# A change to a kernel

A Trainium2 kernel in raw Bass. Each change is traced through the code before it is run; then its result is given, and at the end why.

## The inputs

From the reference program:

~~~python
D_MODEL = 1024
BATCH = 1
SEQ = 512
DEPTH = 1
MIX_WIDTH = D_MODEL
CONV_WIDTH = MIX_WIDTH // 2
CONV_GROUPS = 8
CONV_K = 3
MLSTM_HEADS = 4
MLSTM_V_DIM = (MIX_WIDTH - CONV_WIDTH) // MLSTM_HEADS
MLSTM_QK_DIM = MLSTM_V_DIM // 2
CHUNK = 128
D_FF = 2816
FFN_RESIDUAL_SCALE = 0.5
EPS = 1e-6
NEG_INF = -1e30
IN_SIZES = (CONV_WIDTH, CONV_WIDTH, CONV_WIDTH,
            MLSTM_HEADS * MLSTM_QK_DIM, MLSTM_HEADS * MLSTM_QK_DIM,
            MLSTM_HEADS * MLSTM_V_DIM, MLSTM_HEADS * MLSTM_V_DIM,
            2 * MLSTM_HEADS, 2 * MLSTM_HEADS)
W_IN_COLS = sum(IN_SIZES)
N_HEADS = 16
HEAD_DIM = D_MODEL // N_HEADS
D_ATTN = N_HEADS * HEAD_DIM
BLOCK_Q = 128
SB_SCALE = HEAD_DIM ** -0.5
POOL_WINDOWS = (2, 4, 8, 16)
N_POOL_GROUPS = len(POOL_WINDOWS)
D_POOL = D_MODEL
POOL_GROUP_DIM = D_POOL // N_POOL_GROUPS
SPLITS = (D_ATTN, D_ATTN, D_ATTN, D_ATTN, D_POOL, D_POOL, D_MODEL, D_MODEL)
IN_COLS = sum(SPLITS)
_drawn_inputs = setup_inputs
def setup_inputs(seed=0):
    out = dict(first_inputs(seed))
    for name, value in second_inputs(seed + 1).items():
        if name != "x":
            out[name + "_2"] = value
    return out
def setup_inputs(seed=0):
    import zlib
    import numpy as np
    out = dict(_drawn_inputs(seed))
    spreads = {}
    factors = {'conv_b': 4.475,
     'gate_i_bias': 8.0,
     'mlstm_norm': 3.189,
     'norm_ffn2_post': 3.614,
     'norm_gain_2': 8.0,
     'b_ada_2': 8.0,
     'pool_scale_2': 8.0}
    for name, (base, spread) in spreads.items():
        noise = np.random.default_rng([zlib.crc32(name.encode()), seed]).standard_normal(out[name].shape)
        drawn = base * np.exp(spread * noise) if base else spread * noise
        out[name] = __import__('jax').numpy.asarray(drawn.astype(out[name].dtype))
    for name, factor in factors.items():
        out[name] = (out[name] * factor).astype(out[name].dtype)
    return out
~~~

## The kernel

This version passes the check below. Parts that the changes do not touch are left out, as marked.

~~~python
import concourse.bass as bass
from concourse import mybir
from contextlib import ExitStack
fp32 = mybir.dt.float32
f32r = mybir.dt.float32r
bf16 = mybir.dt.bfloat16
ALU = mybir.AluOpType
ACT = mybir.ActivationFunctionType
P = 128
T = 512
TB = T // P
D = 1024
KD = D // P
FF = 2816
KF = FF // P
SLOT = 2048
# ... lines 17 to 22 stand in the diff
CONV = 512
QO, KO, VO, OO, GO = 3 * CONV, 3 * CONV + 256, 3 * CONV + 512, 3 * CONV + 1024, 3 * CONV + 1536
# ... lines 25 to 27 left out
NFI = 2 * FF // CB
NFO = KF // 2
S_F1I = 0
S_F1O = S_F1I + NFI
S_MIX = S_F1O + NFO
S_MO = S_MIX + 12
S_F2I = S_MO + 4
S_F2O = S_F2I + NFI
S_ATT = S_F2O + NFO
S_POOL = S_ATT + 2 * PAIRS
S_FIN = S_POOL + 9
S_OUT = S_FIN + 16
S_END = S_OUT + 4
# ... lines 41 to 57 left out
        self.engine, self.sem, self.base, self.n, self.i, self.per = engine, sem, 0, 0, None, 0
# ... lines 59 to 63 left out
    def link(self, instruction):
        self.n += 1
        at = self.base + self.n
        if self.i is not None:
            at = self.i * self.per + at
        instruction.then_inc(self.sem, 1)
        self.engine.wait_ge(self.sem, at)
def program(nc, a, out):
    with ExitStack() as ctx:
        keep = ctx
        def sb(name, shape, dt=fp32, where=None):
            return (where or keep).enter_context(nc.sbuf_tensor(name, shape, dt))
        def sem(name):
            return ctx.enter_context(nc.semaphore(name))
        xT = sb("xT", [P, KD, T])
        ah = sb("ah", [P, KD, T], f32r)
        al = sb("al", [P, KD, T], f32r)
        raw = [sb(f"raw{i}", [P, SLOT]) for i in range(2)]
        wh = [sb(f"wh{i}", [P, SLOT], f32r) for i in range(2)]
# ... lines 83 to 88 stand in the diff
        maskF = sb("maskF", [P, P])
        maskB = sb("maskB", [P, P])
        identb = sb("identb", [P, P], bf16)
        maskS = sb("maskS", [P, P], bf16)
        zero1 = sb("zero1", [P, 1])
        par_rows = sb("par_rows", [P, P])
        par = sb("par", [P, P])
# ... lines 96 to 98 left out
        mod = sb("mod", [P, 24])
        gmod = sb("gmod", [P, KD])
        cT = sb("cT", [P, TB, 64])
        invc = sb("invc", [P, 4, 16])
        h7 = sb("h7", [P, T])
# ... lines 104 to 109 stand in the diff
            ada = sb("ada", [P, 3 * D], where=phase)
        with ExitStack() as phase:
            xtok = sb("xtok", [P, TB, D], where=phase)
# ... lines 113 to 118 stand in the diff
            Nm = sb("Nm", [P, 4, T], where=phase)
            mrow = sb("mrow", [64, T], where=phase)
            erow = sb("erow", [64, T], where=phase)
# ... lines 122 to 124 left out
            kS = sb("kS", [P, T], where=phase)
            cgS = sb("cgS", [P, 2, T], where=phase)
            ux = sb("ux", [P, 2, T + 2], where=phase)
# ... lines 128 to 139 stand in the diff
            gah = sb("gah", [P, KD, T], f32r, where=phase)
            gal = sb("gal", [P, KD, T], f32r, where=phase)
            with ExitStack() as inner:
# ... lines 143 to 168 left out
        ps = ctx.enter_context(nc.psum_tensor("ps", [P, 8, T], fp32))
        raw_full = [sem(f"raw_full{i}") for i in range(2)]
        hi_done, lo_done = sem("hi_done"), sem("lo_done")
# ... lines 172 to 180 stand in the diff
        h7_done = sem("h7_done")
        sc_done, ada_in, ada_step, ada_mm, mod_done = sem("sc_done"), sem("ada_in"), sem("ada_step"), sem("ada_mm"), sem("mod_done")
        act_self, dve_self, pool_self = sem("act_self"), sem("dve_self"), sem("pool_self")
        gpad, gw_hi, gw_lo, gate_mm = sem("gpad"), sem("gw_hi"), sem("gw_lo"), sem("gate_mm")
        z_done, abs_done, ln_done, rows_done, erow_done = sem("z_done"), sem("abs_done"), sem("ln_done"), sem("rows_done"), sem("erow_done")
# ... lines 186 to 189 left out
        y_done = sem("y_done")
        att_init = sem("att_init")
        q_mm, sig_done, w_done, t_mm, thi_done, tlo_done = sem("q_mm"), sem("sig_done"), sem("w_done"), sem("t_mm"), sem("thi_done"), sem("tlo_done")
        v_mm, vhi_done, vlo_done, pv_mm, ga_done, gah_done, gal_done = sem("v_mm"), sem("vhi_done"), sem("vlo_done"), sem("pv_mm"), sem("ga_done"), sem("gah_done"), sem("gal_done")
        qe_done, ke_done, ve_done, sz_done, zs_done = sem("qe_done"), sem("ke_done"), sem("ve_done"), sem("sz_done"), sem("zs_done")
# ... lines 195 to 201 stand in the diff
        col, n_par = {}, 0
        for name, rows in vectors:
            col[name] = n_par
            n_par += rows
        def pcol(name, k):
            return par[:, col[name] + k:col[name] + k + 1]
# ... lines 208 to 224 left out
        def _(sp):
# ... lines 226 to 234 left out
            def ffn(base_in, w_in, base_out, w_out):
                with sp.Fori(0, NFI // 2) as i:
                    gate, up = sp.snap(i * CB), sp.snap(i * CB + FF)
                    sp.wait_ge(lo_done, i * 2 + max(base_in - 1, 0))
                    load(base_in, w_in[:, :, bass.ds(gate, CB)])
                    sp.wait_ge(lo_done, i * 2 + base_in)
                    load(base_in + 1, w_in[:, :, bass.ds(up, CB)])
                with sp.Fori(0, NFO // 2) as i:
                    chunk = [sp.snap(i * 4), sp.snap(i * 4 + 2)]
                    for j in range(2):
                        sp.wait_ge(lo_done, i * 2 + (base_out + j - 1))
                        load(base_out + j, w_out[:, bass.ds(chunk[j], 2), :])
                sp.wait_ge(lo_done, base_out + NFO - 2)
                load(base_out + NFO - 1, w_out[:, 2 * (NFO - 1):2 * NFO, :])
# ... lines 249 to 275 left out
            with sp.Fori(1, 5) as c:
                at = [sp.snap(c * CB + (c0 - CB)) for c0 in (6 * D, 0, 7 * D, 0)]
                for j, w in enumerate((WHI, WBA, WHI, WBB)):
                    sp.wait_ge(lo_done, c * 4 + (S_FIN + j - 5))
                    load(S_FIN + j, w[:, :, bass.ds(at[j], CB)])
# ... lines 281 to 290 stand in the diff
            landed[n] = landed.get(n - 2, 0) + 16 * (2 if n in double else 1)
        @block.gpsimd
        def _(pool):
            chain = Chain(pool, pool_self)
# ... lines 295 to 314 left out
            with pool.Fori(0, 3 * KD) as j:
# ... lines 316 to 321 left out
                chain.link(nc.gpsimd.tensor_tensor(ada_raw[:, 0:2, :], ada_raw[:, 0:2, :], ada_raw[:, 2:4, :], ALU.add))
                nc.gpsimd.tensor_tensor(ada[:, bass.ds(j * P, P)], ada_raw[:, 0, :], ada_raw[:, 1, :],
                                        ALU.add).then_inc(ada_step, 1)
# ... lines 325 to 331 stand in the diff
            nc.gpsimd.memset(gl[:].bitcast(fp32), 0.0).then_inc(gpad, 1)
            pool.wait_ge(slot_used, S_ATT)
# ... lines 334 to 345 left out
        for s in MSLOTS:
# ... lines 347 to 353 stand in the diff
        def _(act):
            chain = Chain(act, act_self)
            at = 0
            for name, rows in vectors:
                act.dma_start(par_rows[at:at + rows, :], flat(a[name]).rearrange("(r p) -> r p", p=P)).then_inc(par_in, 16)
# ... lines 359 to 366 left out
            def hi(n, i=0):
                step = landed[n] - landed[n - 2] if n >= 2 else 16
                act.wait_ge(raw_full[n % 2], i * step + landed[n])
# ... lines 370 to 414 stand in the diff
                        unit(j + 2, i)
# ... lines 416 to 434 stand in the diff
                act.wait_ge(wk_mm, work[0])
                source = ps[:, 4 + (work[0] - 1) % 2, :]
                nc.scalar.activation(target, source if view is None else view(source), ACT.Copy, scale=scale).then_inc(wk_free, 1)
            n_slot = 0
            for step in MIXER:
# ... lines 440 to 493 left out
                elif kind == "hn":
# ... lines 495 to 499 left out
                    nc.scalar.activation(tt[:, h, :], tt[:, h, :], ACT.Sqrt).then_inc(hsr_done, 1)
            act.wait_ge(slot_used, S_MO)
# ... lines 502 to 514 stand in the diff
                if kind == "Q":
# ... lines 516 to 521 left out
                elif kind == "V":
                    act.wait_ge(v_mm, r + 1)
                    act.wait_ge(pv_mm, r * 2)
                    bank = ps[:, 6, :].rearrange("p (b d) -> p b d", d=P)
# ... lines 526 to 606 left out
            for j in range(4):
                act.wait_ge(mg_done, j + 1)
# ... lines 609 to 674 stand in the diff
                        unit(j + 2, i)
# ... lines 676 to 694 stand in the diff
                last = nc.vector.tensor_tensor(gl[:, :, cols], gw[:, :, HEADS * q:HEADS * q + HEADS],
# ... lines 696 to 701 stand in the diff
                if kind == "slot":
                    p, what = step[1:]
                    b = 2 * (n_slot % 2)
                    lo(S_MIX + n_slot + 2)
                    n_slot += 1
                    if what == "hc":
# ... lines 708 to 711 left out
                        for tap in (1, 0, 2):
# ... lines 713 to 718 left out
                            chain.link(last)
                    elif what == "bg":
                        dve.wait_ge(slot_used, S_MIX + n_slot)
# ... lines 722 to 728 stand in the diff
                elif kind == "rows":
                    dve.wait_ge(z_done, 1)
                    nc.vector.scalar_tensor_tensor(lrow, zrow, -1.0, zrow, ALU.mult, ALU.min).then_inc(abs_done, 1)
# ... lines 732 to 769 left out
                elif kind == "hn":
# ... lines 771 to 777 left out
                    nc.vector.tensor_tensor(yT[:, 4 + head, :], dt_[:], sgo[:, h, :], ALU.mult).then_inc(y_done, 1)
            for j in range(4):
# ... lines 780 to 792 stand in the diff
                if kind == "Q":
# ... lines 794 to 800 left out
                elif kind == "V":
                    dve.wait_ge(vhi_done, r + 1)
                    bank = ps[:, 6, :].rearrange("p (b d) -> p b d", d=P)
# ... lines 804 to 895 left out
            with dve.Fori(0, 4) as c:
                for j in range(4):
# ... lines 898 to 905 left out
                    elif j == 3:
# ... lines 907 to 910 left out
                        nc.vector.tensor_tensor(mg[:, bass.ds(c * 2, 2), :], m1[:], m2[:], ALU.add).then_inc(mg_done, 1)
            for j in range(4):
                dve.wait_ge(rhi_done, R_OUT + j + 1)
                nc.vector.tensor_tensor(al[:, 2 * j:2 * j + 2, :], mg[:, 2 * j:2 * j + 2, :], ah[:, 2 * j:2 * j + 2, :].bitcast(fp32),
# ... lines 915 to 928 stand in the diff
                nc.tensor.matmul(bank, w[0], m[0], start=start, stop=False)
                nc.tensor.matmul(bank, w[0], m[1], start=False, stop=False)
# ... lines 931 to 945 stand in the diff
                pe.wait_ge(rlo_done, ready)
                for kk in range(2):
                    for c in blocks:
                        if kk == 0 and before:
                            before(c)
                        at = slice(kk * D + c * P, kk * D + (c + 1) * P)
# ... lines 952 to 1001 stand in the diff
                if work[0] > 2:
                    pe.wait_ge(wk_free, work[0] - 2)
                return ps[:, 4 + (work[0] - 1) % 2, :]
            n_slot = 0
            for step in MIXER:
                kind = step[0]
# ... lines 1008 to 1023 stand in the diff
                    for b in range(TB):
                        last = nc.tensor.transpose(bank[:, b * 64:(b + 1) * 64], crow[:, b * P:(b + 1) * P], ident[0:64, 0:64])
# ... lines 1026 to 1046 left out
                elif kind == "mm":
# ... lines 1048 to 1052 left out
                    order = range(TB) if d == 0 else range(TB - 1, -1, -1)
# ... lines 1054 to 1058 left out
                elif kind == "hn":
                    p, h = step[1:]
                    pe.wait_ge(hsq_done, 2 * p + h + 1)
# ... lines 1062 to 1074 stand in the diff
                    i = step[2]
                    idx, n = 4 * h + i, (i + 1) * P
# ... lines 1077 to 1080 left out
                    bank, d = ps[:, 4 + idx % 2, :], slice(DK * h, DK * h + DK)
# ... lines 1082 to 1109 left out
                def steps(k):
                    for step in ATT_STEPS.get(8 * j + k, []):
                        att_step(step, r)
# ... lines 1113 to 1145 left out
            with pe.Fori(0, 4) as c:
                for j, moving in enumerate(((ah, al), (gah, gal), (ah, al), (dh, dl))):
# ... lines 1148 to 1154 left out
                    if j == 3:
# ... lines 1156 to 1171 stand in the diff
    from concourse import mybir as m
# ... lines 1173 to 1182 left out
~~~

## The check

Each version is built for the chip and then run in the instruction-level simulator with its race detector on. The run must end, and the outputs must be finite and agree with the reference within bounds. A version can fail by a data race, a semaphore race, a deadlock, NaN or inf, wrong values, a read of memory that it has not written, or a refusal by the build. The simulator fills memory that was never written with NaN and refuses most reads of bytes that still belong to an earlier tile.

## Change 1, to the kernel above

~~~diff
--- before.py
+++ after.py
@@ -17,6 +17,7 @@
 CB = SLOT // KD
 EPS = 1e-6
 NEG = -1e30
+ORDER = [7, 6, 4, 0, 1, 2, 3, 5]
 HEADS = 4
 DK = 64
 DV = 128
@@ -83,6 +84,9 @@
         wl = [sb(f"wl{i}", [P, SLOT], f32r) for i in range(2)]
         sq = sb("sq", [P, 2, T])
         rstd = sb("rstd", [P, T])
+        r4 = sb("r4", [P, TB])
+        diag = sb("diag", [P, TB, P])
+        scrap = sb("scrap", [P, 4])
         tt = sb("tt", [P, 2, T])
         ident = sb("ident", [P, P])
         ones = sb("ones", [P, P])
@@ -104,6 +108,7 @@
         with ExitStack() as phase:
             hid = sb("hid", [P, KF, T], where=phase)
             sg = sb("sg", [P, 2, T], where=phase)
+            gt = sb("gt", [P, 2, T], where=phase)
             rh = sb("rh", [P, 2, 2, T], f32r, where=phase)
             rl = sb("rl", [P, 2, 2, T], f32r, where=phase)
             ada_raw = sb("ada_raw", [P, KD, P], where=phase)
@@ -113,6 +118,9 @@
         with ExitStack() as phase:
             outS = sb("outS", [P, TB, D], where=phase)
         with ExitStack() as phase:
+            with ExitStack() as inner:
+                gh = sb("gh", [P, KD, P], f32r, where=inner)
+                gl = sb("gl", [P, KD, P], f32r, where=inner)
             E = sb("E", [P, 2, TB, T], where=phase)
             Sx = sb("Sx", [P, TB, T], where=phase)
             Mb = sb("Mb", [P, 4, T], where=phase)
@@ -128,12 +136,8 @@
             ct = sb("ct", [P, 2, T], where=phase)
             sgo = sb("sgo", [P, 2, T], where=phase)
             hs = sb("hs", [P, 2, T], where=phase)
-            dg = sb("dg", [P, TB, P], where=phase)
-            with ExitStack() as inner:
-                gh = sb("gh", [P, KD, P], f32r, where=inner)
-                gl = sb("gl", [P, KD, P], f32r, where=inner)
             yT = sb("yT", [P, KD, T], where=phase)
-        dt_ = h7
+        dt_, dg = h7, diag
         zrow, lrow = E[:, 0, 0, :], E[:, 0, 1, :]
         frow, brow, crow = E[0:64, 0, 2, :], E[0:64, 0, 3, :], E[0:64, 1, 0, :]
         with ExitStack() as phase:
@@ -172,9 +176,12 @@
         slot_used = sem("slot_used")
         x_in, par_in = sem("x_in"), sem("par_in")
         const_done, par_cols, par_ready = sem("const_done"), sem("par_cols"), sem("par_ready")
-        xt_mm, xt_free = sem("xt_mm"), sem("xt_free")
+        xt_mm = sem("xt_mm")
         x_ready = sem("x_ready")
         sq_done, sum_acc, var_done, rstd_done = sem("sq_done"), sem("sum_acc"), sem("var_done"), sem("rstd_done")
+        diag_done, rb_done = sem("diag_done"), sem("rb_done")
+        bank_done = sem("bank_done")
+        gt_done, ut_done = sem("gt_done"), sem("ut_done")
         t_done, ah_done, a_ready = sem("t_done"), sem("ah_done"), sem("a_ready")
         silu_done, hid_ready = sem("silu_done"), sem("hid_ready")
         rhi_done, rlo_done = sem("rhi_done"), sem("rlo_done")
@@ -195,7 +202,7 @@
         u_in, zsig, zb_done, d_done, dhi_done, dlo_done = sem("u_in"), sem("zsig"), sem("zb_done"), sem("d_done"), sem("dhi_done"), sem("dlo_done")
         pw_mm, yb_t, ybh_done, ybl_done = sem("pw_mm"), sem("yb_t"), sem("ybh_done"), sem("ybl_done")
         sm_done, m_done, mg_done = sem("sm_done"), sem("m_done"), sem("mg_done")
-        ot_mm, ot_done, out_done = sem("ot_mm"), sem("ot_done"), sem("out_done")
+        ot_mm, ota_done, otv_done, out_done = sem("ot_mm"), sem("ota_done"), sem("otv_done"), sem("out_done")
         vectors = [("norm_ffn1_pre", 8), ("norm_ffn1_post", 8), ("norm_mix_pre", 8), ("norm_mix_post", 8),
                    ("norm_ffn2_pre", 8), ("norm_ffn2_post", 8), ("norm_gain_2", 8), ("final_gain_2", 8),
                    ("c_2", 8), ("b_ada_2", 24), ("pool_scale_2", 8), ("conv_w", 12), ("conv_b", 4), ("mlstm_norm", 4)]
@@ -281,10 +288,13 @@
             for j in range(4):
                 sp.wait_ge(lo_done, S_OUT + j - 1)
                 load(S_OUT + j, WHO[:, 2 * j:2 * j + 2, :])
-            sp.wait_ge(ot_done, KD)
-            for b in range(TB):
-                sp.dma_start(out[0, b * P:(b + 1) * P, :], outS[:, b, :]).then_inc(out_done, 16)
-            sp.wait_ge(out_done, 16 * TB)
+            view = out.rearrange("o (b p) c -> p (o b) c", p=P)
+            half = slice(0, D // 2), slice(D // 2, D)
+            sp.wait_ge(ota_done, 3)
+            sp.wait_ge(otv_done, 5)
+            for c in half:
+                sp.dma_start(view[:, :, c], outS[:, :, c]).then_inc(out_done, 16)
+            sp.wait_ge(out_done, 16 * 2)
         double = {S_MIX + j for j, s in enumerate(MSLOTS) if s[2] == "qk"} | set(range(S_ATT, S_POOL + 2))
         landed = {}
         for n in range(S_END):
@@ -325,7 +335,6 @@
                 pool.wait_ge(ada_step, j + 1)
             chain.leave(3 * KD)
             pool.wait_ge(slot_used, S_MIX)
-            pool.wait_ge(ada_mm, 1)
             nc.gpsimd.memset(gh[:].bitcast(fp32), 0.0)
             nc.gpsimd.memset(ux[:, :, 0:1], 0.0)
             nc.gpsimd.memset(ux[:, :, T + 1:T + 2], 0.0)
@@ -347,7 +356,11 @@
             tally[s[2] in DVE_EVAC] += 1
             evacuated.append((pf_dve if s[2] in DVE_EVAC else pf_act, tally[s[2] in DVE_EVAC]))
         R_F1, R_MO, R_F2, R_OUT = 0, NFO, NFO + 4, 2 * NFO + 4
-        LAST = [7, 0, 1, 2, 3, 4, 5, 6]
+        def whole(o, last, j):
+            return (bank_done, 7 * o + j + 1) if j < 7 else (slot_used, last + 1)
+        T_OF = {1: 0, 2: 1, 3: 2, 5: 3, 6: 4, 7: 5}
+        OUT_ORDER = ORDER[1:] + ORDER[:1]
+        OUT_ACT, OUT_DVE = [1, 4, 7], [0, 2, 3, 5, 6]
         def span(direction, b):
             return (b * P, T) if direction == 0 else (0, (b + 1) * P)
         @block.scalar
@@ -370,45 +383,59 @@
                 if n >= 2:
                     act.wait_ge(slot_used, i * 2 + (n - 1))
                 nc.scalar.activation(wh[n % 2][:], raw[n % 2][:], ACT.Copy).then_inc(hi_done, 1)
-            def squares(stage, ready, order=range(KD), banks=False):
-                for j, k in enumerate(order):
+            def squares(stage, ready, banks=False):
+                for j, k in enumerate(ORDER):
                     ready(j, k)
                     if 8 * stage + j >= 2:
                         act.wait_ge(sum_acc, 8 * stage + j - 1)
                     source = xT[:, k, :] if not banks else ps[:, k, :] if k < 7 else h7[:]
                     nc.scalar.activation(sq[:, j % 2, :], source, ACT.Square).then_inc(sq_done, 1)
+            def root(stage):
                 act.wait_ge(var_done, stage + 1)
-                nc.scalar.activation(rstd[:], rstd[:], ACT.Sqrt).then_inc(rstd_done, 1)
+                nc.scalar.activation(r4[:], r4[:], ACT.Sqrt).then_inc(rstd_done, 1)
+            def load_root(n):
+                nc.scalar.activation(scrap[:, n:n + 1], zero1[:], ACT.Sqrt)
             def pre_norm(stage, pre, x_stage, shift=False):
                 squares(stage, lambda j, k: act.wait_ge(x_ready, 8 * x_stage + j + 1))
-                for k in range(KD):
-                    act.wait_ge(t_done, 8 * stage + k + 1)
+                root(stage)
+                for j, k in enumerate(ORDER):
+                    act.wait_ge(t_done, 8 * T_OF[stage] + j + 1)
                     if shift:
-                        nc.scalar.activation(ah[:, k, :], tt[:, k % 2, :], ACT.Identity, bias=mod[:, k:k + 1]).then_inc(ah_done, 1)
+                        nc.scalar.activation(ah[:, k, :], tt[:, j % 2, :], ACT.Identity, bias=mod[:, k:k + 1]).then_inc(ah_done, 1)
                     else:
-                        nc.scalar.activation(ah[:, k, :], tt[:, k % 2, :], ACT.Copy).then_inc(ah_done, 1)
-            def post_norm(stage, last):
+                        nc.scalar.activation(ah[:, k, :], tt[:, j % 2, :], ACT.Copy).then_inc(ah_done, 1)
+            def scaled_hi(pre, x_stage, gain):
+                for j, k in enumerate(ORDER):
+                    act.wait_ge(x_ready, 8 * x_stage + j + 1)
+                    nc.scalar.activation(ah[:, k, :], xT[:, k, :], ACT.Copy, scale=pcol(gain, k)).then_inc(ah_done, 1)
+            def post_norm(stage, o, last):
+                load_root(o)
                 def ready(j, k):
-                    if j == 0:
-                        act.wait_ge(slot_used, last + 1)
                     if k == 7:
-                        act.wait_ge(h7_done, (stage + 1) // 2)
+                        act.wait_ge(h7_done, o + 1)
+                    else:
+                        act.wait_ge(*whole(o, last, j))
                 squares(stage, ready, banks=True)
-            def out_hi(first, j, source, target, ready):
-                ready()
-                nc.scalar.activation(target, source, ACT.Copy).then_inc(rhi_done, 1)
-            def ffn(f, base_in, base_out):
-                with act.Fori(0, NFI // 2) as i:
-                    hi(base_in + 2, i)
-                    act.wait_ge(hid_ready, i + f * NFO)
-                    nc.scalar.activation(sg[:], ps[:, 0:2, :], ACT.Silu).then_inc(silu_done, 1)
-                    hi(base_in + 3, i)
+                root(stage)
+            def ffn(f, stage, base_in, base_out):
                 def unit(j, i=0):
                     act.wait_ge(hid_ready, i * 2 + (f * NFO + j + 1))
-                    act.wait_ge(slot_used, i * 2 + (base_out + j - 1))
+                    if j >= 2:
+                        act.wait_ge(slot_used, i * 2 + (base_out + j - 1))
                     nc.scalar.activation(rh[:, j % 2, :, :], hid[:, bass.ds(i * 4 + 2 * j, 2), :], ACT.Copy).then_inc(rhi_done, 1)
-                unit(0)
-                unit(1)
+                def pair(i, units=()):
+                    hi(base_in + 2, i)
+                    if isinstance(i, int) and i == 0:
+                        root(stage)
+                    for j in units:
+                        unit(j)
+                    act.wait_ge(gt_done, i + (f * NFO + 1))
+                    nc.scalar.activation(sg[:], gt[:], ACT.Silu).then_inc(silu_done, 1)
+                    hi(base_in + 3, i)
+                pair(0)
+                with act.Fori(1, NFO - 1) as i:
+                    pair(i)
+                pair(NFO - 1, (0, 1))
                 with act.Fori(0, 4) as i:
                     for j in range(2):
                         hi(base_out + j + 2, i)
@@ -416,19 +443,22 @@
                 hi(base_out + 10)
                 unit(10)
                 hi(base_out + 11)
-                hi(base_out + 12)
             hi(0)
+            act.wait_ge(par_ready, 1)
+            scaled_hi(0, 0, "norm_ffn1_pre")
             hi(1)
-            act.wait_ge(par_ready, 1)
+            squares(0, lambda j, k: None)
             nc.scalar.activation(sc[:], par[:, col["c_2"]:col["c_2"] + KD], ACT.Silu).then_inc(sc_done, 1)
-            pre_norm(0, 0, 0)
-            ffn(0, S_F1I, S_F1O)
-            post_norm(1, S_MIX - 1)
+            act.wait_ge(const_done, 1)
+            load_root(3)
+            ffn(0, 0, S_F1I, S_F1O)
+            post_norm(1, 0, S_MIX - 1)
             act.wait_ge(gpad, 1)
             for q in range(4):
                 instruction = nc.scalar.activation(gh[:, :, 32 * q:32 * q + HEADS], gw[:, :, HEADS * q:HEADS * q + HEADS], ACT.Copy)
             instruction.then_inc(gw_hi, 1)
             pre_norm(2, 1, 1)
+            hi(S_MIX + 1)
             work = [0]
             def from_work(target, view=None, scale=1.0):
                 work[0] += 1
@@ -502,13 +532,16 @@
             for j in range(4):
                 act.wait_ge(pf_dve if j < 2 else y_done, 2 * (j + 1) if j < 2 else 2 * (j - 1))
                 nc.scalar.activation(ah[:, 2 * j:2 * j + 2, :], yT[:, 2 * j:2 * j + 2, :], ACT.Copy).then_inc(rhi_done, 1)
-            for j in range(4):
+            for j in range(3):
                 hi(S_MO + j + 2)
-            post_norm(3, S_F2I - 1)
-            pre_norm(4, 2, 2)
-            ffn(1, S_F2I, S_F2O)
-            post_norm(5, S_ATT - 1)
+            post_norm(3, 1, S_F2I - 1)
+            scaled_hi(2, 2, "norm_ffn2_pre")
+            hi(S_F2I + 1)
+            squares(4, lambda j, k: None)
+            ffn(1, 4, S_F2I, S_F2O)
+            post_norm(5, 2, S_ATT - 1)
             pre_norm(6, 3, 3, shift=True)
+            hi(S_ATT + 1)
             act.wait_ge(att_init, 1)
             def att_step(step, r):
                 kind, h = step[0], step[1] if len(step) > 1 else 0
@@ -609,66 +642,103 @@
                 nc.scalar.activation(ah[:, 2 * j:2 * j + 2, :], mg[:, 2 * j:2 * j + 2, :], ACT.Copy).then_inc(rhi_done, 1)
             for j in range(2):
                 hi(S_OUT + j + 2)
-            squares(7, lambda j, k: act.wait_ge(x_ready, 8 * 4 + j + 1), order=LAST)
-            for k in range(KD):
-                act.wait_ge(ot_mm, k + 1)
-                nc.scalar.activation(outS[:, :, k * P:(k + 1) * P], ps[:, 4 + k % 2, :].rearrange("p (b d) -> p b d", d=P),
-                                     ACT.Copy).then_inc(ot_done, 1)
+            load_root(3)
+            squares(7, lambda j, k: act.wait_ge(x_ready, 8 * 4 + j + 1))
+            root(7)
+            act.wait_ge(rstd_done, 8)
+            for n in OUT_ACT:
+                act.wait_ge(ot_mm, n + 1)
+                k = OUT_ORDER[n]
+                for b in range(TB):
+                    last = nc.scalar.activation(outS[:, b, k * P:(k + 1) * P], ps[:, k, b * P:(b + 1) * P], ACT.Copy, scale=r4[:, b:b + 1])
+                last.then_inc(ota_done, 1)
         @block.vector
         def _(dve):
             chain = Chain(dve, dve_self)
             def lo(n, i=0):
                 dve.wait_ge(hi_done, i * 2 + (n + 1))
                 nc.vector.tensor_tensor(wl[n % 2][:], raw[n % 2][:], wh[n % 2][:].bitcast(fp32), ALU.subtract).then_inc(lo_done, 1)
-            def variance(stage):
+            def variance(stage, bank, spread=True):
                 dve.wait_ge(sum_acc, 8 * stage + 8)
-                chain.link(nc.vector.tensor_scalar(rstd[:], ps[:, 7, :], 1.0 / D, EPS, ALU.mult, ALU.add))
-                nc.vector.reciprocal(rstd[:], rstd[:]).then_inc(var_done, 1)
+                chain.link(nc.vector.tensor_scalar(r4[:], ps[:, bank, 0:TB], 1.0 / D, EPS, ALU.mult, ALU.add))
+                nc.vector.reciprocal(r4[:], r4[:]).then_inc(var_done, 1)
                 dve.wait_ge(rstd_done, stage + 1)
+                if spread:
+                    nc.vector.tensor_tensor(diag[:], ident[:].unsqueeze(1).to_broadcast([P, TB, P]),
+                                            r4[:].unsqueeze(2).to_broadcast([P, TB, P]), ALU.mult).then_inc(diag_done, 1)
+                    dve.wait_ge(rb_done, stage + 1)
             def pre_norm(stage, pre, gain, shift=False):
-                variance(stage)
-                def scaled(k):
-                    if k >= 2:
-                        dve.wait_ge(a_ready, 8 * pre + k - 1)
-                    nc.vector.scalar_tensor_tensor(tt[:, k % 2, :], xT[:, k, :], gain(k), rstd[:], ALU.mult, ALU.mult).then_inc(t_done, 1)
+                variance(stage, 4)
+                def scaled(j):
+                    if j >= 2:
+                        dve.wait_ge(a_ready, 8 * pre + j - 1)
+                    k = ORDER[j]
+                    nc.vector.scalar_tensor_tensor(tt[:, j % 2, :], xT[:, k, :], gain(k), ps[:, 4, :], ALU.mult, ALU.mult).then_inc(t_done, 1)
                 scaled(0)
-                for k in range(KD):
-                    if k + 1 < KD:
-                        scaled(k + 1)
-                    dve.wait_ge(ah_done, 8 * pre + k + 1)
+                for j, k in enumerate(ORDER):
+                    if j + 1 < KD:
+                        scaled(j + 1)
+                    dve.wait_ge(ah_done, 8 * pre + j + 1)
                     if shift:
-                        nc.vector.scalar_tensor_tensor(al[:, k, :], tt[:, k % 2, :], mod[:, k:k + 1], ah[:, k, :].bitcast(fp32),
+                        nc.vector.scalar_tensor_tensor(al[:, k, :], tt[:, j % 2, :], mod[:, k:k + 1], ah[:, k, :].bitcast(fp32),
                                                        ALU.add, ALU.subtract).then_inc(a_ready, 1)
                     else:
-                        nc.vector.tensor_tensor(al[:, k, :], tt[:, k % 2, :], ah[:, k, :].bitcast(fp32), ALU.subtract).then_inc(a_ready, 1)
-            def post_norm(stage, last, gain, factor, x_stage):
-                dve.wait_ge(slot_used, last + 1)
+                        nc.vector.tensor_tensor(al[:, k, :], tt[:, j % 2, :], ah[:, k, :].bitcast(fp32), ALU.subtract).then_inc(a_ready, 1)
+            def scaled_lo(j, pre, gain):
+                k = ORDER[j]
+                dve.wait_ge(ah_done, 8 * pre + j + 1)
+                nc.vector.scalar_tensor_tensor(al[:, k, :], xT[:, k, :], pcol(gain, k), ah[:, k, :].bitcast(fp32),
+                                               ALU.mult, ALU.subtract).then_inc(a_ready, 1)
+            def post_norm(stage, o, last, gain, factor, x_stage, after=None):
+                dve.wait_ge(*whole(o, last, 0))
                 nc.vector.tensor_copy(h7[:], ps[:, 7, :]).then_inc(h7_done, 1)
-                variance(stage)
-                def scaled(k):
-                    if k >= 2:
-                        dve.wait_ge(x_ready, 8 * x_stage + k - 1)
-                    nc.vector.scalar_tensor_tensor(tt[:, k % 2, :], ps[:, k, :] if k < 7 else h7[:], pcol(gain, k), rstd[:],
+                variance(stage, 7)
+                chain.link(nc.vector.tensor_copy(rstd[:], ps[:, 7, :]))
+                def scaled(j):
+                    if j >= 2:
+                        dve.wait_ge(x_ready, 8 * x_stage + j - 1)
+                    k = ORDER[j]
+                    dve.wait_ge(*whole(o, last, j))
+                    nc.vector.scalar_tensor_tensor(tt[:, j % 2, :], ps[:, k, :] if k < 7 else h7[:], pcol(gain, k), rstd[:],
                                                    ALU.mult, ALU.mult).then_inc(t_done, 1)
                 scaled(0)
-                for k in range(KD):
-                    if k + 1 < KD:
-                        scaled(k + 1)
-                    dve.wait_ge(t_done, 8 * stage + k + 1)
-                    nc.vector.scalar_tensor_tensor(xT[:, k, :], tt[:, k % 2, :], factor, xT[:, k, :], ALU.mult, ALU.add).then_inc(x_ready, 1)
-            def ffn(f, base_in, base_out):
-                with dve.Fori(0, NFI // 2) as i:
-                    lo(base_in + 2, i)
-                    lo(base_in + 3, i)
-                    dve.wait_ge(silu_done, i + (f * NFO + 1))
-                    dve.wait_ge(slot_used, i * 2 + (base_in + 2))
-                    nc.vector.tensor_tensor(hid[:, bass.ds(i * 2, 2), :], sg[:], ps[:, 2:4, :], ALU.mult).then_inc(hid_ready, 1)
+                for j, k in enumerate(ORDER):
+                    if j + 1 < KD:
+                        scaled(j + 1)
+                    dve.wait_ge(t_done, 8 * T_OF[stage] + j + 1)
+                    nc.vector.scalar_tensor_tensor(xT[:, k, :], tt[:, j % 2, :], factor, xT[:, k, :], ALU.mult, ALU.add).then_inc(x_ready, 1)
+                    if after and j:
+                        after(j - 1)
+                if after:
+                    after(KD - 1)
+            def ffn(f, stage, base_in, base_out):
+                r2 = rstd[:].unsqueeze(1).to_broadcast([P, 2, T])
                 def unit(j, i=0):
                     dve.wait_ge(rhi_done, i * 2 + ((R_F1, R_F2)[f] + j + 1))
                     nc.vector.tensor_tensor(rl[:, j % 2, :, :], hid[:, bass.ds(i * 4 + 2 * j, 2), :],
                                             rh[:, j % 2, :, :].bitcast(fp32), ALU.subtract).then_inc(rlo_done, 1)
-                unit(0)
-                unit(1)
+                def pair(i, units=()):
+                    lo(base_in + 2, i)
+                    if isinstance(i, int) and i == 0:
+                        variance(stage, 4)
+                        chain.link(nc.vector.tensor_copy(rstd[:], ps[:, 4, :]))
+                    else:
+                        dve.wait_ge(hid_ready, i + f * NFO)
+                    dve.wait_ge(slot_used, i * 2 + (base_in + 1))
+                    gate = ps[:, 6:8, :] if isinstance(i, int) and i == 0 else ps[:, 0:2, :]
+                    nc.vector.tensor_tensor(gt[:], gate, r2, ALU.mult).then_inc(gt_done, 1)
+                    for j in units:
+                        unit(j)
+                    dve.wait_ge(silu_done, i + (f * NFO + 1))
+                    dve.wait_ge(slot_used, i * 2 + (base_in + 2))
+                    nc.vector.tensor_tensor(gt[:], sg[:], ps[:, 2:4, :], ALU.mult).then_inc(ut_done, 1)
+                    dve.wait_ge(ut_done, i + (f * NFO + 1))
+                    nc.vector.tensor_tensor(hid[:, bass.ds(i * 2, 2), :], gt[:], r2, ALU.mult).then_inc(hid_ready, 1)
+                    lo(base_in + 3, i)
+                pair(0)
+                with dve.Fori(1, NFO - 1) as i:
+                    pair(i)
+                pair(NFO - 1, (0, 1))
                 with dve.Fori(0, 4) as i:
                     for j in range(2):
                         lo(base_out + j + 2, i)
@@ -676,19 +746,19 @@
                 lo(base_out + 10)
                 unit(10)
                 lo(base_out + 11)
-                lo(base_out + 12)
             nc.vector.memset(gbias[:], 0.0).then_inc(par_cols, 1)
-            dve.wait_ge(xt_mm, 1)
+            for j, k in enumerate(ORDER):
+                dve.wait_ge(xt_mm, j + 1)
+                nc.vector.tensor_copy(xT[:, k, :], ps[:, j % 4, :]).then_inc(x_ready, 1)
+            dve.wait_ge(xt_mm, KD + 1)
             nc.vector.tensor_copy(par[:, 0:n_par], ps[:, 7, 0:n_par]).then_inc(par_ready, 1)
-            for k in range(KD):
-                dve.wait_ge(xt_mm, k + 2)
-                nc.vector.tensor_copy(xT[:, k, :], ps[:, k % 4, :]).then_inc(x_ready, 1)
             lo(0)
+            dve.wait_ge(par_ready, 1)
+            for j in range(KD):
+                scaled_lo(j, 0, "norm_ffn1_pre")
             lo(1)
-            dve.wait_ge(par_ready, 1)
-            pre_norm(0, 0, lambda k: pcol("norm_ffn1_pre", k))
-            ffn(0, S_F1I, S_F1O)
-            post_norm(1, S_MIX - 1, "norm_ffn1_post", 0.5, 1)
+            ffn(0, 0, S_F1I, S_F1O)
+            post_norm(1, 0, S_MIX - 1, "norm_ffn1_post", 0.5, 1)
             dve.wait_ge(gw_hi, 1)
             for q in range(4):
                 cols = slice(32 * q, 32 * q + HEADS)
@@ -696,6 +766,7 @@
                                                gh[:, :, cols].bitcast(fp32), ALU.subtract)
             last.then_inc(gw_lo, 1)
             pre_norm(2, 1, lambda k: pcol("norm_mix_pre", k))
+            lo(S_MIX + 1)
             n_slot = 0
             for step in MIXER:
                 kind = step[0]
@@ -722,7 +793,7 @@
                         nc.vector.tensor_tensor(yT[:, 2 * p:2 * p + 2, :], ct[:], ps[:, b:b + 2, :], ALU.mult).then_inc(pf_dve, 1)
                 elif kind == "gates":
                     dve.wait_ge(ada_mm, 1)
-                    nc.vector.tensor_tensor(mod[:], ps[:, 0, 0:24], par[:, col["b_ada_2"]:col["b_ada_2"] + 24], ALU.add).then_inc(mod_done, 1)
+                    nc.vector.tensor_tensor(mod[:], ps[:, 7, 0:24], par[:, col["b_ada_2"]:col["b_ada_2"] + 24], ALU.add).then_inc(mod_done, 1)
                     dve.wait_ge(mod_done, 1)
                     chain.link(nc.vector.tensor_scalar(gmod[:], mod[:, 8:16], 1.0, None, ALU.add))
                     chain.link(nc.vector.tensor_tensor(gmod[:], gmod[:], par[:, col["norm_gain_2"]:col["norm_gain_2"] + 8], ALU.mult))
@@ -780,13 +851,14 @@
                 dve.wait_ge(rhi_done, R_MO + j + 1)
                 nc.vector.tensor_tensor(al[:, 2 * j:2 * j + 2, :], yT[:, 2 * j:2 * j + 2, :], ah[:, 2 * j:2 * j + 2, :].bitcast(fp32),
                                         ALU.subtract).then_inc(rlo_done, 1)
-            for j in range(4):
+            for j in range(3):
                 lo(S_MO + j + 2)
-            post_norm(3, S_F2I - 1, "norm_mix_post", 1.0, 2)
-            pre_norm(4, 2, lambda k: pcol("norm_ffn2_pre", k))
-            ffn(1, S_F2I, S_F2O)
-            post_norm(5, S_ATT - 1, "norm_ffn2_post", 0.5, 3)
+            post_norm(3, 1, S_F2I - 1, "norm_mix_post", 1.0, 2, after=lambda j: scaled_lo(j, 2, "norm_ffn2_pre"))
+            lo(S_F2I + 1)
+            ffn(1, 4, S_F2I, S_F2O)
+            post_norm(5, 2, S_ATT - 1, "norm_ffn2_post", 0.5, 3)
             pre_norm(6, 3, lambda k: gmod[:, k:k + 1], shift=True)
+            lo(S_ATT + 1)
             dve.wait_ge(att_init, 1)
             def att_step(step, r):
                 kind, h = step[0], step[1] if len(step) > 1 else 0
@@ -915,14 +987,25 @@
                                         ALU.subtract).then_inc(rlo_done, 1)
             for j in range(2):
                 lo(S_OUT + j + 2)
-            dve.wait_ge(slot_used, S_END)
-            for k in LAST:
+            def gained(j):
+                k = ORDER[j]
+                dve.wait_ge(x_ready, 8 * 4 + j + 1)
+                if j >= 3:
+                    dve.wait_ge(ot_mm, j - 2)
+                target = h7[:] if k == 7 else tt[:, j % 2, :]
+                nc.vector.tensor_scalar(target, xT[:, k, :], pcol("final_gain_2", k), None, ALU.mult).then_inc(t_done, 1)
+            for j, k in enumerate(ORDER):
+                dve.wait_ge(*whole(3, S_END - 1, j))
                 nc.vector.scalar_tensor_tensor(xT[:, k, :], ps[:, k, :], mod[:, 16 + k:17 + k], xT[:, k, :], ALU.mult, ALU.add).then_inc(x_ready, 1)
-            variance(7)
-            for k in range(KD):
-                if k >= 2:
-                    dve.wait_ge(ot_mm, k - 1)
-                nc.vector.scalar_tensor_tensor(tt[:, k % 2, :], xT[:, k, :], pcol("final_gain_2", k), rstd[:], ALU.mult, ALU.mult).then_inc(t_done, 1)
+                if j:
+                    gained(j - 1)
+            gained(KD - 1)
+            variance(7, 7, spread=False)
+            for n in OUT_DVE:
+                dve.wait_ge(ot_mm, n + 1)
+                k = OUT_ORDER[n]
+                nc.vector.tensor_tensor(outS[:, :, k * P:(k + 1) * P], ps[:, k, :].rearrange("p (b d) -> p b d", d=P),
+                                        r4[:].unsqueeze(2).to_broadcast([P, TB, P]), ALU.mult).then_inc(otv_done, 1)
         @block.tensor
         def _(pe):
             def three(bank, w, m, start, stop):
@@ -931,15 +1014,15 @@
                 return nc.tensor.matmul(bank, w[1], m[0], start=False, stop=stop)
             def in_slot(n, i, banks, moving, steps=None, ready=None, each=2):
                 pe.wait_ge(lo_done, i * each + (n + 1))
-                for k in range(KD):
+                for j, k in enumerate(ORDER):
                     if steps:
-                        steps(k)
+                        steps(j)
                     if ready is not None:
-                        pe.wait_ge(a_ready, 8 * ready + k + 1)
+                        pe.wait_ge(a_ready, 8 * ready + j + 1)
                     for c in range(2):
                         at = slice(k * CB + c * P, k * CB + (c + 1) * P)
                         last = three(ps[:, banks + c, :], (wh[n % 2][:, at], wl[n % 2][:, at]),
-                                     (moving[0][:, k, :], moving[1][:, k, :]), k == 0, k == KD - 1)
+                                     (moving[0][:, k, :], moving[1][:, k, :]), j == 0, j == KD - 1)
                 last.then_inc(slot_used, 1)
             def out_slot(n, i, moving, ready, first=False, last=False, blocks=range(KD), before=None):
                 pe.wait_ge(lo_done, i * 2 + (n + 1))
@@ -952,50 +1035,83 @@
                         end = three(ps[:, c, :], (wh[n % 2][:, at], wl[n % 2][:, at]), (moving[0][:, kk, :], moving[1][:, kk, :]),
                                     first and kk == 0, last and kk == 1)
                 end.then_inc(slot_used, 1)
-            def sums(stage, before=None):
+            def last_slot(n, moving, ready, o, stage, before=None, whole_bank=None):
+                pe.wait_ge(lo_done, n + 1)
+                pe.wait_ge(rlo_done, ready)
+                for j, c in enumerate(ORDER):
+                    for kk in range(2):
+                        at = slice(kk * D + c * P, kk * D + (c + 1) * P)
+                        end = three(ps[:, c, :], (wh[n % 2][:, at], wl[n % 2][:, at]), (moving[0][:, kk, :], moving[1][:, kk, :]),
+                                    False, kk == 1)
+                    end.then_inc(bank_done if j < 7 else slot_used, 1)
+                    if j >= 2:
+                        if j == 2:
+                            before()
+                        sum_of(stage, 7, j - 2)
+                        if whole_bank:
+                            whole_bank(j - 2)
+                for j in (6, 7):
+                    sum_of(stage, 7, j)
+                    if whole_bank:
+                        whole_bank(j)
+            def sum_of(stage, bank, j):
+                pe.wait_ge(sq_done, 8 * stage + j + 1)
+                for b in range(TB):
+                    last = nc.tensor.matmul(ps[:, bank, b:b + 1], sq[:, j % 2, b * P:(b + 1) * P], ones[:, 0:1],
+                                            start=j == 0 and b == 0, stop=j == KD - 1 and b == TB - 1)
+                last.then_inc(sum_acc, 1)
+            def sums(stage, bank):
                 for j in range(KD):
-                    pe.wait_ge(sq_done, 8 * stage + j + 1)
-                    if j == 0 and before:
-                        before()
-                    nc.tensor.matmul(ps[:, 7, :], ones[:], sq[:, j % 2, :], start=j == 0, stop=j == KD - 1).then_inc(sum_acc, 1)
-            def ffn(f, pre, base_in, base_out):
-                with pe.Fori(0, NFI // 2) as i:
-                    pe.wait_ge(silu_done, i + f * NFO)
-                    in_slot(base_in, i, 0, (ah, al), ready=pre)
-                    pe.wait_ge(hid_ready, i + f * NFO)
-                    in_slot(base_in + 1, i, 2, (ah, al))
+                    sum_of(stage, bank, j)
+            def spread(stage, bank):
+                pe.wait_ge(diag_done, stage + 1)
+                nc.tensor.matmul(ps[:, bank, :], ones[:], diag[:].rearrange("p b t -> p (b t)"), start=True, stop=True).then_inc(rb_done, 1)
+            def ffn(f, pre, stage, base_in, base_out, o):
+                def pair(i):
+                    first = isinstance(i, int) and i == 0
+                    if not first:
+                        pe.wait_ge(gt_done, i + f * NFO)
+                        in_slot(base_in, i, 0, (ah, al))
+                    else:
+                        if f:
+                            pe.wait_ge(t_done, 8 * T_OF[3] + 2)
+                        in_slot(base_in, 0, 6, (ah, al), ready=pre)
+                        sums(stage, 4)
+                    if f or not first:
+                        pe.wait_ge(ut_done, i + f * NFO)
+                    in_slot(base_in + 1, i, 2, (ah, al), steps=(lambda j: spread(stage, 4) if j == 3 else None) if first else None)
+                pair(0)
+                with pe.Fori(1, NFO) as i:
+                    pair(i)
                 def unit(j, i=0, **more):
                     out_slot(base_out + j, i, (rh[:, j % 2, :, :], rl[:, j % 2, :, :]), i * 2 + ((R_F1, R_F2)[f] + j + 1), **more)
                 def free(c):
                     if c == 0:
-                        pe.wait_ge(silu_done, (f + 1) * NFO)
+                        pe.wait_ge(gt_done, (f + 1) * NFO)
                     if c == 2:
-                        pe.wait_ge(hid_ready, (f + 1) * NFO)
+                        pe.wait_ge(ut_done, (f + 1) * NFO)
                 unit(0, first=True, blocks=[4, 5, 6, 7, 0, 1, 2, 3], before=free)
                 with pe.Fori(0, 4) as i:
                     unit(1, i)
                     unit(2, i)
                 unit(9)
-                unit(10, last=True)
+                last_slot(base_out + 10, (rh[:, 0, :, :], rl[:, 0, :, :]), (R_F1, R_F2)[f] + 11, o, stage + 1,
+                          lambda: pe.wait_ge(h7_done, o + 1))
+                spread(stage + 1, 7)
             pe.wait_ge(const_done, 1)
+            pe.wait_ge(x_in, 16 * TB)
+            for j, k in enumerate(ORDER):
+                if j >= 4:
+                    pe.wait_ge(x_ready, j - 3)
+                for b in range(TB):
+                    last = nc.tensor.transpose(ps[:, j % 4, b * P:(b + 1) * P], xtok[:, b, k * P:(k + 1) * P], ident[:])
+                last.then_inc(xt_mm, 1)
             pe.wait_ge(par_in, 16 * (len(vectors) + 5))
             nc.tensor.transpose(ps[:, 7, 0:n_par], par_rows[0:n_par, :], ident[0:n_par, 0:n_par]).then_inc(xt_mm, 1)
-            pe.wait_ge(x_in, 16 * TB)
-            for k in range(KD):
-                if k >= 4:
-                    pe.wait_ge(x_ready, k - 3)
-                for b in range(TB):
-                    last = nc.tensor.transpose(ps[:, k % 4, b * P:(b + 1) * P], xtok[:, b, k * P:(k + 1) * P], ident[:])
-                last.then_inc(xt_mm, 1)
-            sums(0, lambda: pe.wait_ge(par_ready, 1))
-            ffn(0, 0, S_F1I, S_F1O)
-            sums(1, lambda: pe.wait_ge(h7_done, 1))
-            pe.wait_ge(ada_step, 3 * KD)
-            pe.wait_ge(t_done, 8 * 1 + 1)
-            for j in range(3 * KD):
-                last = nc.tensor.matmul(ps[:, 0, j:j + 1], ada[:, j * P:(j + 1) * P], ones[:, 0:1], start=True, stop=True)
-            last.then_inc(ada_mm, 1)
-            sums(2)
+            ffn(0, 0, 0, S_F1I, S_F1O, 0)
+            pe.wait_ge(t_done, 8 * T_OF[1] + 3)
+            sums(2, 4)
+            spread(2, 4)
             work = [0]
             def use_work():
                 work[0] += 1
@@ -1008,16 +1124,18 @@
                 if kind == "slot":
                     if n_slot >= 2:
                         pe.wait_ge(*evacuated[n_slot - 2])
-                    elif n_slot == 0:
-                        pe.wait_ge(mod_done, 1)
                     in_slot(S_MIX + n_slot, 0, 2 * (n_slot % 2), (ah, al))
                     n_slot += 1
                 elif kind == "gates":
                     pe.wait_ge(gw_lo, 1)
-                    for k in range(KD):
-                        pe.wait_ge(a_ready, 8 * 1 + k + 1)
-                        last = three(ps[:, 6, :], (gh[:, k, :], gl[:, k, :]), (ah[:, k, :], al[:, k, :]), k == 0, k == KD - 1)
+                    for j, k in enumerate(ORDER):
+                        pe.wait_ge(a_ready, 8 * 1 + j + 1)
+                        last = three(ps[:, 6, :], (gh[:, k, :], gl[:, k, :]), (ah[:, k, :], al[:, k, :]), j == 0, j == KD - 1)
                     last.then_inc(gate_mm, 1)
+                    pe.wait_ge(ada_step, 3 * KD)
+                    for j in range(3 * KD):
+                        last = nc.tensor.matmul(ps[:, 7, j:j + 1], ada[:, j * P:(j + 1) * P], ones[:, 0:1], start=True, stop=True)
+                    last.then_inc(ada_mm, 1)
                 elif kind == "cols":
                     pe.wait_ge(rows_done, 1)
                     bank = use_work()
@@ -1062,13 +1180,14 @@
                     nc.tensor.matmul(use_work(), ones[:], sq[:, h, :], start=True, stop=True).then_inc(wk_mm, 1)
             pe.wait_ge(pf_dve, 4)
             pe.wait_ge(y_done, 4)
-            for j in range(4):
-                out_slot(S_MO + j, 0, (ah[:, 2 * j:2 * j + 2, :], al[:, 2 * j:2 * j + 2, :]), R_MO + j + 1, first=j == 0, last=j == 3)
-            sums(3, lambda: pe.wait_ge(h7_done, 2))
-            sums(4)
-            ffn(1, 2, S_F2I, S_F2O)
-            sums(5, lambda: pe.wait_ge(h7_done, 3))
-            sums(6)
+            for j in range(3):
+                out_slot(S_MO + j, 0, (ah[:, 2 * j:2 * j + 2, :], al[:, 2 * j:2 * j + 2, :]), R_MO + j + 1, first=j == 0)
+            last_slot(S_F2I - 1, (ah[:, 6:8, :], al[:, 6:8, :]), R_MO + 4, 1, 3, lambda: pe.wait_ge(h7_done, 2))
+            spread(3, 7)
+            ffn(1, 2, 4, S_F2I, S_F2O, 2)
+            pe.wait_ge(t_done, 8 * T_OF[5] + 3)
+            sums(6, 4)
+            spread(6, 4)
             def att_step(step, r):
                 kind, h = step[0], step[1] if len(step) > 1 else 0
                 if kind == "Q":
@@ -1156,16 +1275,18 @@
                         pe.wait_ge(ybl_done, 4)
                     in_slot(S_FIN + j, c, 2 * (j % 2), moving, each=4)
             pe.wait_ge(m_done, 8)
-            for j in range(4):
-                out_slot(S_OUT + j, 0, (ah[:, 2 * j:2 * j + 2, :], al[:, 2 * j:2 * j + 2, :]), R_OUT + j + 1, first=j == 0, last=j == 3)
-            sums(7)
-            for k in range(KD):
-                pe.wait_ge(t_done, 8 * 7 + k + 1)
-                if k >= 2:
-                    pe.wait_ge(ot_done, k - 1)
+            for j in range(3):
+                out_slot(S_OUT + j, 0, (ah[:, 2 * j:2 * j + 2, :], al[:, 2 * j:2 * j + 2, :]), R_OUT + j + 1, first=j == 0)
+            def turn(j):
+                k = ORDER[j]
+                pe.wait_ge(t_done, 8 * T_OF[7] + j + 1)
                 for b in range(TB):
-                    last = nc.tensor.transpose(ps[:, 4 + k % 2, b * P:(b + 1) * P], tt[:, k % 2, b * P:(b + 1) * P], ident[:])
+                    source = h7[:, b * P:(b + 1) * P] if k == 7 else tt[:, j % 2, b * P:(b + 1) * P]
+                    last = nc.tensor.transpose(ps[:, k, b * P:(b + 1) * P], source, ident[:])
                 last.then_inc(ot_mm, 1)
+            last_slot(S_END - 1, (ah[:, 6:8, :], al[:, 6:8, :]), R_OUT + 4, 3, 7, lambda: None, lambda j: turn(j) if j else None)
+            pe.wait_ge(var_done, 8)
+            turn(0)
 def kernel(**inputs):
     import numpy as np
     import concourse.bacc as bacc
~~~

### Trace

1. The hunks in order:
 - `ORDER`, a channel-block order.
 - New kept buffers `r4`, `diag`, `scrap`.
 - `gt` in the FFN phase.
 - `gh`/`gl` move under `E`; `dg` becomes `diag`.
 - New semaphores.
 - The output DMA becomes two halves.
 - Pool loses `wait_ge(ada_mm, 1)`.
 - `whole`, `T_OF`, `OUT_ORDER`.
 - ACT: `root`, `scaled_hi`, `pair`, shifted `hi` calls.
 - DVE: variance on `[P, TB]`, `scaled_lo`, `pair`, `gained`.
 - PE: `last_slot`, `sum_of`, `spread`, FFN banks 6 and 7 for the first gate, the ada matmul in bank 7, and `turn`.

2. Space. `gt` adds 4096 bytes to the FFN phase: hid 45056, sg 4096, gt 4096, rh 8192, rl 8192, ada_raw 4096, ada 12288, so 86016. Printed kept buffers come to about 117.7 KB, plus three lines left out. The total is near 204 KB against about 212,800 bytes usable. The attention phase grows by only 2080 bytes, and its own total cannot be formed.

3. Does dropping the `ada_mm` wait let Pool overwrite `ada`? `ada` now sits at 73728–86016. `gh`/`gl` sit at 0–8192, over `hid`, whose readers precede `slot_used` = S_MIX. `ux` ends at 55312 + X, where X is the size of omitted lines 122–124. The old mixer phase was 86032 + X over about 116 KB kept, so X is at most about 10 KB and `ux` ends below 66 KB. It misses `ada`.

4. `yT` does overlap `ada` (it starts at 67600 + X). Could it be written before the ada matmul? That depends on whether "gates" comes first in MIXER. In the old code PE slot 0 waited on `mod_done`. A DVE slot step runs `lo(S_MIX + n_slot + 2)`, which needs `hi(S_MIX+2)`, hence slot 0, hence `mod_done` from DVE's "gates". A slot before "gates" would have deadlocked the passing code, so "gates" is first. DVE passes `wait_ge(ada_mm, 1)` before it writes `yT`; slot results consumed by ACT also follow PE's ada matmuls, which complete in program order.

5. `gh`/`gl` occupy exactly `E[:, 0]`, where `zrow` lies. `zrow` comes from bank 6, so its writer needs `gate_mm`, after the last read of `gh`; that wait is in omitted lines.

6. Sums. `sum_of` uses `start=j == 0 and b == 0`. The Trainium skill's PSUM page says that such a matmul clears the bits of the whole bank and a later one without it overwrites where the bit is clear. Columns 1–3 at j=0 therefore overwrite, and j=1..7 add. Output partition is the token, so `r4[p, b]` is right. `spread` yields sum over p of ones·ident[p,t]·r4[p,b] = r4[t,b] in column b·128+t, the broadcast wanted.

7. Counters. Stages 0..7 run in the same order on PE, ACT and DVE, each with 8 `sum_acc`. `t_done` is now made in stages 1,2,3,5,6,7, matching `T_OF` 0..5. `x_ready` groups 0..4 and `a_ready` groups 0..3 hold. `last_slot` gives 7 `bank_done` and one `slot_used`, matching `whole`.

8. Start, for deadlock. ACT: `hi(0)`, `scaled_hi`, `hi(1)`, squares. DVE: copies, `lo(0)`, `scaled_lo`, `lo(1)`. PE: slot 0 into banks 6, 7, then `sums(0, 4)`. Squares j≥2 wait on `sum_acc`, which PE reaches because slot 0 needs only `lo(0)` and `a_ready`. Then `hi(2)` needs `slot_used` 1; DVE's `lo(2)` and `variance` follow, with ACT's `root` between. PE slot 1 at j=3 runs `spread`, waiting on `diag_done`, while DVE waits on `rb_done`. No cycle.

9. FFN trips. Trip 0: `gt` from banks 6:8, silu, `ut_done`, hid, `lo(3)`. Trip 5: PE waits `gt_done` 5 before banks 0–1 and `ut_done` 5 before banks 2–3; DVE waits `hid_ready` 5 before rewriting `gt`. Trip 10: ACT does units 0 and 1 before silu; they need `hid_ready` 1 and 2, already met, and DVE's matching units need only `rhi_done`. `sg` is rewritten after `gt_done` i+1, which DVE issues after its own `ut_done` i wait. `free` then waits for `gt_done` and `ut_done` 11.

10. Slot numbering. `hi(base_out+11)` is S_MIX and the removed +12 reappears as `hi(S_MIX+1)` after `pre_norm`. MO covers S_MO+2..S_F2I, then S_F2I+1; S_ATT+1 likewise. DVE mirrors each. No gap or repeat.

11. Post-norm banks. DVE copies bank 7 to `h7` at `bank_done` 7·o+1; PE's `before()` at j=2 waits for that before the sums reuse bank 7. Other banks are read by ACT first and by DVE only after all sums. For the second FFN, PE waits `t_done` 18, so banks 7 and 6 are finished; later banks follow `a_ready`. For the mixer, `t_done` 3 frees bank 4 (j=2) before `sums(2, 4)`.

12. Does anything overwrite bank 4 while `pre_norm` still reads it? In the mixer, "gates" waits on all eight `a_ready` before any work bank. `in_slot` runs `steps(j)` before its `a_ready` wait, and in attention the step placement is left out; the steps depend on DVE and ACT work that follows `pre_norm` in those programs.

13. Is old `ah`/`al` still being read when `scaled_hi(2, 2)` writes it? Its first `x_ready` (17) follows `variance(3)`, which needs `sum_acc` 32, issued after every MO matmul. `al` follows `ah_done`. Closed.

14. Tail. Targets: j=0 `h7`, j=1 `tt[1]`, j=2 `tt[0]`, j=3 `tt[1]` after `ot_mm` 1, which is `turn(1)`; j=7 waits `ot_mm` 5, `turn(5)`, the previous reader of `tt[1]`. PE at index j does `sum_of(j-2)` then `turn(j-2)`; `gained(j-2)` runs after bank j-1 and needs `turn(j-4)`, already issued. No cycle. Bank 7 sums start only after `sq_done`, hence after DVE read bank 7. `turn(0)` waits `var_done` 8, after DVE's read of the sums. `OUT_ORDER` = 6,4,0,1,2,3,5,7 matches the `ot_mm` order; ACT takes 3 and DVE 5, as the SP waits require.

15. Operands. `Copy` with `scale=` a `[P,1]` pointer is an operand form that the ScalarE page grants to ACTIVATE. Each DVE product has at most one PSUM input. `scrap` is written only; `zero1` is covered by `const_done`.

16. Arithmetic. rstd is factored out of the FFN matmul: `gt` = gate·r, silu, then ·up·r. This equals the normalised form, and the hi/lo split uses x·gain on both sides.

17. Weighing: no fault found in the printed lines. The riskiest access is the longer-lived `ada` beneath `yT`, closed by "gates" being first and DVE's `wait_ge(ada_mm, 1)`. What remains is the omitted attention step placement and unseen builder checks. The forecast is a pass.

Verdict before the run: it passes the check (chance of passing: 80 in 100).

### Result

The version passed the check.

## Why change 1 passed

A near version failed with a data race:

~~~text
RaceCondition: Single-core race (core 0)
READ(r4) without proper synchronization with prior op WRITE(r4) which is Activation instruction #695, but this READ is only synchronized with Activation instructions through #694.
Prior Instruction I-1516 : ACT Activation wait:S[var_done]>=8 out=[dt.float32@r4_set:[[4, 128], [1, 4]]] in=[dt.float32@r4_set:[[4, 128], [1, 4]], 0, 1, 0] func=ActivationFunctionType.Sqrt  update:S[rstd_done]++1
Current Instruction I-1518 : ACT Activation wait:S[ot_mm]>=2 out=[dt.float32@outS_set+512:[[4096, 128], [1, 128]]] in=[dt.float32@ps_set+2048:[[4096, 128], [1, 128]], 0, dt.float32@r4_set:[[4, 128], [1, 1]], 0] func=ActivationFunctionType.Copy 
~~~

From that version to this one:

~~~diff
--- before.py
+++ after.py
@@ -646,4 +646,5 @@
             squares(7, lambda j, k: act.wait_ge(x_ready, 8 * 4 + j + 1))
             root(7)
+            act.wait_ge(rstd_done, 8)
             for n in OUT_ACT:
                 act.wait_ge(ot_mm, n + 1)
~~~

The place where the near version broke is the tail of ACT. `root(7)` writes `r4` with a `Sqrt`, and the next ACT instructions read it through `scale=r4[:, b:b + 1]`. The first of them waits on `ot_mm` 2, which is `turn(2)`. PE issues that turn without needing the root, so it does not order the read after the write.

`act.wait_ge(rstd_done, 8)` closes this: `rstd_done` rises when the `Sqrt` itself completes, and stage 7 makes it 8.

The near version lacks only that line. Its message names the pair: I-1516, `Sqrt` on `r4`, updating `rstd_done`, and I-1518, `Copy` waiting only on `ot_mm` 2, with `r4` as an input and ACT synchronised only through #694. Its offsets, `outS` +512 and `ps` +2048, are block 4, which is `OUT_ORDER[1]`.

DVE's read of `r4` was already covered, since `variance` waits on `rstd_done`.

The rule that decides the case comes from the message: queue order on ACT does not make a result visible to a later ACT instruction. The Trainium skill's VectorE page agrees, having measured a ScalarE accumulator output read stale as the next op's `scale`. This exact pair on a chip is not run.

The trace in hindsight. The forecast was right, but no step closed the `r4` read. Step 15 passed the scale pointer as a legal "operand form" and did not ask what orders the `Sqrt` before it; step 14 counted the tail's waits without `rstd_done`.

Step 17, "The riskiest access is the longer-lived `ada`", is false: the near version's failure is ACT reading `r4` after its own write.

Step 3, "X is at most about 10 KB", is lower than the printed sizes support: about 212,800 − 115588 − 86032, or about 11,200 bytes, less three unseen kept lines. `ux` then ends by about 66,500, still below 73728, so its conclusion stands.

Steps 3, 5 and 12 rested on left-out lines; the pass settles their doubts for the simulator.

To carry over. When a change makes ACT read, as a per-partition `scale`, a value that ACT itself has just written, look for a wait on the writer's own completion semaphore between the two; a wait on another engine's count serves only if that count depends on the write.
